# A change to a kernel

A Trainium2 kernel in raw Bass for eight cores. Each change is traced through the code before it is run; then its result is given, and at the end why.

## The reference

~~~python
import jax, jax.numpy as jnp
from jax import lax
import numpy as np
D_MODEL = 1024
BATCH = 4
SEQ = 4096
DEPTH = 2
PLE_DIM = 256
POOL_WINDOWS = (2, 4, 8, 16)
N_POOL_GROUPS = 4
POOL_WIDTH = D_MODEL
POOL_GROUP_DIM = POOL_WIDTH // N_POOL_GROUPS
SGU_WIDTH = D_MODEL
SGU_CHUNK = 128
SGU_GROUPS = 8
SGU_GROUP_DIM = SGU_WIDTH // SGU_GROUPS
N_BRANCH = 2
IN_WIDTH = POOL_WIDTH + 2 * SGU_WIDTH + N_BRANCH * D_MODEL
D_FF = 4 * D_MODEL
EPS = 1e-6
kernel_name = "hybrid_pool_sgu_gated_block"
def rmsnorm(x, g):
    xf = x.astype(jnp.float32)
    y = xf * lax.rsqrt(jnp.mean(xf * xf, axis=-1, keepdims=True) + EPS)
    return (y * g.astype(jnp.float32)).astype(x.dtype)
def layernorm(x, g, b):
    xf = x.astype(jnp.float32)
    mu = jnp.mean(xf, axis=-1, keepdims=True)
    xc = xf - mu
    y = xc * lax.rsqrt(jnp.mean(xc * xc, axis=-1, keepdims=True) + EPS)
    return (y * g.astype(jnp.float32) + b.astype(jnp.float32)).astype(x.dtype)
def pool_mixer(z, pool_w, pool_scale):
    B, S, _ = z.shape
    zf = z.astype(jnp.float32).reshape(B, S, N_POOL_GROUPS, POOL_GROUP_DIM)
    c = jnp.cumsum(zf, axis=1)
    t = jnp.arange(S)
    outs = []
    for gi, w in enumerate(POOL_WINDOWS):
        cg = c[:, :, gi]
        lagged = jnp.pad(cg, ((0, 0), (w, 0), (0, 0)))[:, :S]
        cnt = jnp.minimum(t + 1, w).astype(jnp.float32)[None, :, None]
        outs.append((cg - lagged) / cnt)
    pooled = (jnp.stack(outs, axis=2) - zf).astype(z.dtype)
    mixed = jnp.einsum('bsgc,gcd->bsgd', pooled, pool_w)
    return mixed.reshape(B, S, POOL_WIDTH) * pool_scale
def sgu_mixer(u, v, ln_g, ln_b, w_s, b_s):
    B, S, _ = v.shape
    n_chunks = S // SGU_CHUNK
    vn = layernorm(v, ln_g, ln_b).reshape(B, n_chunks, SGU_CHUNK, SGU_GROUPS, SGU_GROUP_DIM)
    causal = jnp.tril(jnp.ones((SGU_CHUNK, SGU_CHUNK), dtype=bool))
    ws = jnp.where(causal[None], w_s, jnp.zeros_like(w_s))
    mixed = jnp.einsum('hts,bcshd->bcthd', ws, vn) + b_s.T[None, None, :, :, None]
    return u * mixed.reshape(B, S, SGU_WIDTH)
def setup_inputs(seed: int = 0) -> dict:
    key = jax.random.key(seed)
    ks = jax.random.split(key, 24)
    def nrm(k, shape, scale):
        return jax.random.normal(k, shape, jnp.float32) * scale
    def gain(k, shape):
        return 1.0 + 0.05 * jax.random.normal(k, shape, jnp.float32)
    L, D = DEPTH, D_MODEL
    return {
        "x": nrm(ks[0], (BATCH, SEQ, D), 1.0),
        "p": nrm(ks[1], (DEPTH, BATCH, SEQ, PLE_DIM), 1.0),
        "pre_mix_g": gain(ks[2], (L, D)),
        "w_in": nrm(ks[3], (L, D, IN_WIDTH), D ** -0.5),
        "b_in": nrm(ks[4], (L, IN_WIDTH), 0.02),
        "pool_w": nrm(ks[5], (L, N_POOL_GROUPS, POOL_GROUP_DIM, POOL_GROUP_DIM), POOL_GROUP_DIM ** -0.5),
        "pool_scale": gain(ks[6], (L, POOL_WIDTH)),
        "sgu_ln_g": gain(ks[7], (L, SGU_WIDTH)),
        "sgu_ln_b": nrm(ks[8], (L, SGU_WIDTH), 0.02),
        "sgu_w_s": nrm(ks[9], (L, SGU_GROUPS, SGU_CHUNK, SGU_CHUNK), SGU_CHUNK ** -0.5),
        "sgu_b_s": 1.0 + 0.1 * jax.random.normal(ks[10], (L, SGU_GROUPS, SGU_CHUNK), jnp.float32),
        "w_pa": nrm(ks[11], (L, POOL_WIDTH, D), POOL_WIDTH ** -0.5),
        "w_pb": nrm(ks[12], (L, SGU_WIDTH, D), SGU_WIDTH ** -0.5),
        "w_o": nrm(ks[13], (L, D, D), D ** -0.5),
        "post_mix_g": gain(ks[14], (L, D)),
        "pre_ffn_g": gain(ks[15], (L, D)),
        "w_ff1": nrm(ks[16], (L, D, D_FF), D ** -0.5),
        "w_ff2": nrm(ks[17], (L, D_FF, D), D_FF ** -0.5),
        "post_ffn_g": gain(ks[18], (L, D)),
        "w_ple_gate": nrm(ks[19], (L, D, D), D ** -0.5),
        "w_ple_proj": nrm(ks[20], (L, PLE_DIM, D), PLE_DIM ** -0.5),
        "post_ple_g": gain(ks[21], (L, D)),
    }
def reference(x, p, pre_mix_g, w_in, b_in, pool_w, pool_scale, sgu_ln_g, sgu_ln_b, sgu_w_s,
              sgu_b_s, w_pa, w_pb, w_o, post_mix_g, pre_ffn_g, w_ff1, w_ff2, post_ffn_g,
              w_ple_gate, w_ple_proj, post_ple_g):
    B, S, D = x.shape
    for i in range(DEPTH):
        h = rmsnorm(x, pre_mix_g[i])
        proj = h @ w_in[i] + b_in[i]
        z = proj[..., :POOL_WIDTH]
        uv = jax.nn.gelu(proj[..., POOL_WIDTH:POOL_WIDTH + 2 * SGU_WIDTH])
        gates = jax.nn.sigmoid(proj[..., POOL_WIDTH + 2 * SGU_WIDTH:]).reshape(B, S, N_BRANCH, D)
        u, v = uv[..., :SGU_WIDTH], uv[..., SGU_WIDTH:]
        ya = pool_mixer(z, pool_w[i], pool_scale[i]) @ w_pa[i]
        yb = sgu_mixer(u, v, sgu_ln_g[i], sgu_ln_b[i], sgu_w_s[i], sgu_b_s[i]) @ w_pb[i]
        merged = gates[:, :, 0] * ya + gates[:, :, 1] * yb
        x = x + rmsnorm(merged @ w_o[i], post_mix_g[i])
        h = rmsnorm(x, pre_ffn_g[i])
        f = jnp.square(jax.nn.relu(h @ w_ff1[i])) @ w_ff2[i]
        x = x + rmsnorm(f, post_ffn_g[i])
        gate = jax.nn.sigmoid(x @ w_ple_gate[i])
        e = p[i] @ w_ple_proj[i]
        x = x + rmsnorm(gate * e, post_ple_g[i])
    return x
~~~

## The kernel

This version passes the check below. Parts that the changes do not touch are left out, as marked.

~~~python
import numpy as np
import concourse.bass as bass
import concourse.mybir as mybir
from contextlib import ExitStack
from concourse.bass_utils import run_bass_kernel_spmd
F32 = mybir.dt.float32
BF16 = mybir.dt.bfloat16
AF = mybir.ActivationFunctionType
ALU = mybir.AluOpType
D = 1024
L = 2
NCORES = 8
OWN = 2048
HALO = 128
NTOK = OWN + HALO
TT = 512
NTILE = 4
OWN0 = 32
COLS = OWN0 + TT
EPS = 1e-6
NBLK = 36
# ... lines 22 to 32 stand in the diff
    def __init__(self, const=False):
        self.w = None
        self.rs = []
        self.const = const
class Op:
    __slots__ = ("i", "eng", "fns", "ns", "deps", "sem", "inc", "table", "nominal", "late", "tok", "users",
                 "left", "ready", "end")
    def __init__(self, i, eng, fns, ns, deps, sem, inc, table, nominal, late):
        self.i, self.eng, self.fns, self.ns, self.deps = i, eng, fns, ns, deps
        self.sem, self.inc, self.table, self.nominal, self.late = sem, inc, table, nominal, late
# ... lines 43 to 45 left out
        self.ready = 0.0
        self.end = 0.0
class Prog:
    ENG = ("pe", "act", "dve", "pool", "sp")
# ... lines 50 to 55 left out
    def add_sem(self, key, handle):
        self.semh[key] = handle
    def _record(self, eng, fns, ns, reads, writes, sem, inc, table=None, late=0.0):
# ... lines 59 to 66 left out
        op = Op(len(self.ops), eng, fns, ns, deps, sem, inc, table, self.clock, late)
# ... lines 68 to 77 left out
    def op(self, eng, ns, fn, reads=(), writes=(), table=None, late=0.0):
        return self._record(eng, [fn], ns, reads, writes, eng, 1, table, late)
    def group(self, fns, ns, reads=(), writes=()):
        return self._record("pe", fns, ns, reads, writes, "pe", 1)
    def dma(self, eng, sem, fn, ns, reads=(), writes=()):
        return self._record(eng, [fn], ns, reads, writes, sem, 16)
    def _schedule(self):
        order = {k: [] for k in self.ENG}
# ... lines 86 to 88 left out
        for o in self.ops:
            o.left = len(o.deps)
            o.ready = 0.0
            for d in o.deps:
                d.users.append(o)
            if o.eng not in self.FREE:
# ... lines 95 to 101 stand in the diff
        while left:
            best = None
            for k in self.ENG:
                if k in self.FREE:
# ... lines 106 to 115 stand in the diff
                            x += 2500.0
                        if key is None or (x, o.i) < key:
                            pick, key = o, (x, o.i)
# ... lines 119 to 133 left out
            if k in self.FREE:
                pools[k].remove(o)
                dur = o.ns
                if o.table is not None and o.table != table:
# ... lines 138 to 143 stand in the diff
            else:
                head[k] += 1
                free[k] = t + 100.0
# ... lines 147 to 155 left out
    def build(self, final_eng, final):
        order = self._schedule()
# ... lines 158 to 162 left out
        for k in self.ENG:
            seen = {}
            q = self.q[k]
            for o in order[k]:
# ... lines 167 to 169 left out
                q.append(lambda e, fn=o.fns[-1], s=s, n=o.inc: fn(e).then_inc(s, n))
            if k == final_eng:
                self._waits(k, final, seen, q)
    def _waits(self, k, deps, seen, q):
# ... lines 174 to 182 left out
        for key, val in need.items():
            seen[key] = val
            s = self.semh[key]
            q.append(lambda e, s=s, val=val: e.wait_ge(s, val))
def R(n, const=False):
    return [Res(const) for _ in range(n)]
def act_ns(n, psum, ptrs=0):
    return (136.0 if psum else 190.0) + 0.833 * n + 93.0 * ptrs
def dve_ns(n, psum, rate=1.0):
    return (115.0 if psum else 185.0) + 1.042 * n / rate
def build_nc():
    nc = bass.Bass("TRN2", target_bir_lowering=False)
    xT = nc.dram_tensor("xT", [128, 8, NTOK], F32, kind="ExternalInput").ap()
# ... lines 196 to 202 left out
    P = Prog()
    with ExitStack() as es:
        def sb(name, shape, dt):
            return es.enter_context(nc.sbuf_tensor(name, shape, dt))
# ... lines 207 to 210 left out
        CPACK = sb("CPACK", [128, NCONST], F32)
        CV = CPACK[:, 0:L * 64]
        BIN = CPACK[:, L * 64:L * 96]
        CM = CPACK[:, L * 96:L * 96 + 128]
        PC = CPACK[:, L * 96 + 128:NCONST]
# ... lines 216 to 234 stand in the diff
                n = "AB"[s]
                self.xoff = 16 if s == 0 else 32
                self.X = sb("X" + n, [128, 8, COLS - self.xoff], F32)
# ... lines 238 to 244 left out
                both = sb("U56" + n, [128, 8 * (2 * COLS - self.off[5] - self.off[6])], BF16)
                w5 = 8 * (COLS - self.off[5])
                for i in range(7):
                    if i == 5:
                        self.U.append(both[:, 0:w5])
                    elif i == 6:
                        self.U.append(both[:, w5:w5 + 8 * (COLS - self.off[6])])
                    else:
# ... lines 253 to 262 stand in the diff
                for key in ("x", "o", "p", "e0", "e1"):
                    P.add_sem(key + n, es.enter_context(nc.semaphore("s_" + key + n)))
            def u(self, i, c, a, b):
                w = COLS - self.off[i]
                o = self.off[i]
                return self.U[i][:, c * w + a - o: c * w + b - o]
            def rr(self, i, b0, b1):
                cb = self.cb[i]
                return self.rU[i][b0 // cb: (b1 - 1) // cb + 1]
            def flat(self, i, b0, n, dt=F32):
                ap = self.U[i][:, b0 // 2: b0 // 2 + n * (2 if dt == F32 else 1)]
                return ap.bitcast(F32) if dt == F32 else ap
# ... lines 275 to 288 left out
        SA, SB = Stream(0), Stream(1)
# ... lines 290 to 301 left out
        def tmp():
            t = tmn[0]
            tmn[0] = (t + 1) % 3
            return t
# ... lines 306 to 311 left out
        def ps(bks, cbl):
            w = cbl[0][1]
            if len(bks) == 1:
                return PS[:, bks[0], 0:w]
            return PS[:, bks[0]:bks[0] + 2, 0:w]
        def sv(ap, cbl):
            return ap if len(cbl) == 1 else ap.rearrange("p (b w) -> p b w", b=2)
        stream = [(l, j) for _ in range(NTILE // 2) for l in range(L) for j in range(NBLK)]
        wstate = {"issued": 0, "cons": 0}
        def w_issue(behind=()):
            i = wstate["issued"]
            if i >= len(stream):
                return
            l, j = stream[i]
            b = i % NWBUF
            n = 2048 if j in SHORT_BLKS else BLK
            P.dma("pool", "w%d" % b,
                  lambda e: e.dma_start(out=WB[:, b, 0:n], in_=wst[l, j, :, 0:n]), 1.6 * n, reads=list(behind), writes=[rW[b]])
            wstate["issued"] += 1
        def w_take(n):
            i = wstate["cons"]
            wstate["cons"] += n
            return [(i + j) % NWBUF for j in range(n)]
        def cv(l, vi, c):
            col = (l * 8 + vi) * 8 + c
            return CV[:, col:col + 1]
        P.dma("sp", "cst", lambda e: e.dma_start(out=CPACK[:], in_=cpack_d), 700.0, writes=[rC])
# ... lines 339 to 363 stand in the diff
                i = 5 + h
                o = S.off[i]
# ... lines 366 to 371 stand in the diff
            P.dma("sp", "ws", lambda e: e.dma_start(out=wsf, in_=wsT_d[:, l * 1024:(l + 1) * 1024]), 3000.0, writes=rwsf)
# ... lines 373 to 382 stand in the diff
                    PS[:, bk[0], :], ONEF[:], wsf[:, hh * 512:(hh + 1) * 512], start=True, stop=True)],
                    4 * 512 * NS_COL, reads=[rOne] + rwsf, writes=[rPS[bk[0]]])
                for h4 in range(4):
# ... lines 386 to 418 left out
        class Pass:
# ... lines 420 to 472 left out
            def fm(self, b, rhs, rrhs, nk, evac, cbl=None, fis=range(4), kstride=512, kouter=False, perk=False,
# ... lines 474 to 495 left out
                for idx, fi in enumerate(fis):
# ... lines 497 to 506 left out
                    if after is not None:
                        after(fi)
                    yield
            def h(self, k, a, b):
# ... lines 511 to 531 stand in the diff
                o = S.zoff
                base = za if self.halo else 16
                col = l * 32 + fc
# ... lines 535 to 537 left out
                P.op("act", act_ns(zb - za, True, 1), lambda e: e.activation(
                    out=sv(zt[:, za - o: zb - o], self.zcbs), in_=ps(bks, self.zcbs), func=AF.Identity,
                    bias=BIN[:, col:col + 1]), reads=[rPS[bk] for bk in bks] + [rC], writes=rz)
# ... lines 541 to 573 left out
            def chunks(self):
                return ([-1] if (self.halo and self.l == 0) else []) + [0, 1, 2, 3]
            def v_stage(self, bs):
                S, l = self.S, self.l
                for c in self.chunks():
                    for half in range(2):
# ... lines 580 to 585 left out
                        else:
# ... lines 587 to 589 left out
                            rd = S.rU[0]
# ... lines 591 to 602 left out
                            out=ST[:, s, half, :], in_=o), reads=rv, writes=[rST[s]])
                        yield
                    P.op("dve", 150.0, lambda e, c=c, s=s: e.bn_aggr(
# ... lines 606 to 623 stand in the diff
                    else:
                        src, rs = self.vt(c)
# ... lines 626 to 646 stand in the diff
                n = b - a
                bf = BF[:, h * 128:(h + 1) * 128]
                if n == 512:
# ... lines 650 to 668 left out
            def sgu_head(self, h):
                S = self.S
                bk = banks(1)[0]
                fns = [lambda e, c=c: e.matmul(
                    PS[:, bk, c * 128:(c + 1) * 128], S.flat(2, c * 2048 + h * 256, 128, BF16),
# ... lines 674 to 683 stand in the diff
                    fns = []
                    for cc in range(2):
                        for bk, (c0, w) in zip(bks, self.cbs):
# ... lines 687 to 692 left out
                    rp = [rPS[bk] for bk in bks]
# ... lines 694 to 698 left out
                    else:
                        P.op("act", act_ns(self.n, True, 1), lambda e, bks=bks, gi=gi, out=out: e.activation(
                            out=out, in_=ps(bks, self.cbs), func=AF.Identity, scale=cv(l, V_PSCALE, gi)),
                            reads=rp + [rC], writes=[S.rU[0][gi]])
# ... lines 703 to 732 stand in the diff
                rp = [rPS[bk] for bk in bks]
                o, ro = S.f(units, oc, a, b)
                P.op("act", act_ns(self.n, True), lambda e: e.activation(
                    out=sv(self.sq(oc, a, b), self.cbs), in_=ps(bks, self.cbs), func=AF.Square),
                    reads=rp, writes=self.rsq(oc) + rp)
                if oc % 2:
                    P.op("act", act_ns(self.n, True, 1), lambda e: e.activation(
                        out=sv(o, self.cbs), in_=ps(bks, self.cbs), func=AF.Identity, scale=cv(l, vi, oc)),
                        reads=rp + [rC], writes=ro)
                else:
# ... lines 743 to 755 stand in the diff
                bks = tail_ones(self.sq, self.rsq, self.cbs)
                rsqrt_of(S.rb(a, b), S.rRB, bks, self.cbs)
# ... lines 758 to 785 left out
            def post_mix(self):
                self.norm()
# ... lines 788 to 809 stand in the diff
                for dc in range(8):
                    P.op("act", act_ns(self.n, False), lambda e, dc=dc: e.activation(
                        out=self.sq(dc, a, b), in_=S.x(dc, a, b), func=AF.Square), reads=[S.rX[dc]], writes=self.rsq(dc))
            def ffn_eps2(self):
# ... lines 814 to 816 left out
                rp = [rPS[bk] for bk in bks]
                P.op("dve", dve_ns(self.n, True), lambda e: e.tensor_scalar(
                    out=sv(S.rb(a, b), self.cbs), in0=ps(bks, self.cbs), scalar1=1.0 / D, scalar2=EPS,
                    op0=ALU.mult, op1=ALU.add), reads=rp, writes=[S.rRB])
# ... lines 821 to 827 stand in the diff
                    return S.u(u, c, c0, c1)
# ... lines 829 to 840 stand in the diff
                bks = tail_ones(self.sq, self.rsq, self.cbs)
                rb_ = S.rb(a, b)
# ... lines 843 to 849 left out
            def load_p(self):
                S = self.S
                a, b = self.r
                c0 = HALO + self.t * TT - (OWN0 - a)
                P.dma("pool", "pA" if S.s == 0 else "pB", lambda e: e.dma_start(
                    out=S.PB[:, :, 0:self.n], in_=pT[self.l, :, :, c0:c0 + self.n]), 1500.0, writes=[S.rPB])
# ... lines 856 to 862 stand in the diff
                        tb = tmp()
                        gate[fi] = tb
                        t = TMP[:, tb, 0:self.n]
                        P.op("act", act_ns(self.n, True), lambda e: e.activation(
                            out=sv(t, self.cbs), in_=ps(bks, self.cbs), func=AF.Sigmoid),
                            reads=[rPS[bk] for bk in bks], writes=[rTMP[tb]], table="sigmoid")
                    def after(fi, half=half, gate=gate):
                        oc = half * 4 + fi
                        tb = gate[fi]
                        t = TMP[:, tb, 0:self.n]
                        bks = banks(len(self.cbs))
                        rp = [rPS[bk] for bk in bks]
# ... lines 875 to 880 left out
                        P.op("dve", dve_ns(self.n, True), lambda e: e.tensor_tensor(
                            out=sv(o, self.cbs), in0=ps(bks, self.cbs), in1=sv(t, self.cbs), op=ALU.mult),
                            reads=rp + [rTMP[tb]], writes=ro)
# ... lines 884 to 894 stand in the diff
                def ev(fi, bks):
                    pend.append((fi, bks))
                for _ in self.fm(blk, lambda k, c0, c1: S.u(2, k, c0, c1), lambda k: [S.rU[2][k]], 8, ev, kouter=True):
                    while pend:
                        fi, bks = pend.pop(0)
                        evac(fi, bks)
                        after(fi)
                    yield
            def post_ple(self):
# ... lines 904 to 911 left out
        stores = []
        def w_done(S, n=1):
# ... lines 914 to 1011 stand in the diff
        prev.post_ple()
        P.build("sp", stores)
        with nc.Block() as block:
            @block.tensor
            def _(e):
# ... lines 1017 to 1019 left out
            def _(e):
# ... lines 1021 to 1023 left out
            def _(e):
# ... lines 1025 to 1027 left out
            def _(e):
# ... lines 1029 to 1031 left out
            def _(e):
# ... lines 1033 to 1037 left out
def _blk_k512(W, col0):
    K = W.shape[0]
    return W[:, col0:col0 + 512].reshape(K // 128, 128, 512).transpose(1, 0, 2).reshape(128, -1)
def _build_wstream(inp):
# ... lines 1042 to 1051 stand in the diff
        for j in range(8):
            ws[l, 17 + j] = _blk_k512(inp["w_ff1"][l], j * 512)
        w2 = inp["w_ff2"][l]
# ... lines 1055 to 1062 stand in the diff
    x, p = inp["x"], inp["p"]
    B, S, _ = x.shape
    wst = _build_wstream(inp)
# ... lines 1066 to 1074 left out
        for gi, c0 in enumerate((0, 1024, 3072, 4096)):
# ... lines 1076 to 1083 left out
        b, half = c // 2, c % 2
# ... lines 1085 to 1105 left out
    inp = {k: np.asarray(v, dtype=np.float32) for k, v in inputs.items()}
    B, S, _ = inp["x"].shape
# ... lines 1108 to 1114 left out
        b, half = c // 2, c % 2
# ... lines 1116 to 1118 left out
~~~

## The check

Each version is built for the chip and then run in the instruction-level simulator with its race detector on. The run must end, and the outputs must be finite and agree with the reference within bounds. A version can fail by a data race, a semaphore race, a deadlock, NaN or inf, wrong values, a read of memory that it has not written, or a refusal by the build. The simulator fills memory that was never written with NaN and refuses most reads of bytes that still belong to an earlier tile.

## Change 1, to the kernel above

~~~diff
--- before.py
+++ after.py
@@ -22,11 +22,13 @@
 NCONST = L * 96 + 128 + 80
 NWBUF = 4
 BLK = 4096
+SHORT_POOLW, SHORT_PROJ = 10, 34
 V_PREMIX, V_POSTMIX, V_PREFFN, V_POSTFFN, V_POSTPLE, V_PSCALE, V_LNG, V_LNB = range(8)
 POOL_WINDOWS = (2, 4, 8, 16)
-SHORT_BLKS = (10, 33)
+SHORT_BLKS = (SHORT_POOLW, SHORT_PROJ)
 SEM_NS = 90.0
 TABLE_NS = 1300.0
+HOLD_NS = 400.0
 NS_COL = 0.417
 class Res:
     __slots__ = ("w", "rs", "const")
@@ -95,7 +97,7 @@
                 queue[o.eng].append(o)
         head = {k: 0 for k in self.ENG}
         free = {k: 0.0 for k in self.ENG}
-        table = None
+        table, table_end = None, 0.0
         dma_free = 0.0
         pools = {k: [o for o in self.ops if o.eng == k and o.left == 0] for k in self.FREE}
         left = len(self.ops)
@@ -106,10 +108,14 @@
                     ps = pools[k]
                     if not ps:
                         continue
-                    t = max(free[k], min(o.ready for o in ps))
+                    def may(o):
+                        if o.table is None or o.table == table:
+                            return o.ready
+                        return max(o.ready, table_end + HOLD_NS)
+                    t = max(free[k], min(may(o) for o in ps))
                     pick, key = None, None
                     for o in ps:
-                        if o.ready > t:
+                        if may(o) > t:
                             continue
                         x = o.nominal + o.late
                         if o.table is not None and o.table != table:
@@ -138,6 +144,8 @@
                     dur += TABLE_NS
                     table = o.table
                 free[k] = o.end = t + dur
+                if o.table is not None:
+                    table_end = o.end
             elif k == "pe":
                 head[k] += 1
                 free[k] = o.end = t + o.ns
@@ -216,19 +224,24 @@
         ONEB = sb("ONEB", [128, 128], BF16)
         ONEF = sb("ONEF", [128, 128], F32)
         EPSC = sb("EPSC", [128, 1], F32)
+        EPSD = sb("EPSD", [128, 1], F32)
         TMP = sb("TMP", [128, 3, 528], F32)
         S1 = sb("S1", [128, COLS], F32)
         S2 = sb("S2", [128, COLS], F32)
         ZH = sb("ZH", [128, L, 8, 16], F32)
         T16 = sb("T16", [128, 16], F32)
         ST = sb("ST", [128, 2, 2, 6], F32)
+        MVA = sb("MVA", [128, 2, 5, 2], F32)
+        RSTD = sb("RSTD", [128, 2, 5], F32)
+        NMR = sb("NMR", [128, 2, 5], F32)
         PS = es.enter_context(nc.psum_tensor("PS", [128, 8, 512], F32))
-        for key in Prog.ENG + ("cst", "bv", "ws", "bs", "xh") + tuple("w%d" % i for i in range(NWBUF)):
+        for key in Prog.ENG + ("cst", "bv", "ws", "bs", "xh", "f0", "f1", "f2", "f3") + tuple("w%d" % i for i in range(NWBUF)):
             P.add_sem(key, es.enter_context(nc.semaphore("s_" + key)))
         rW, rPS, rTMP, rST = R(NWBUF), R(8), R(3), R(2)
         rBF, rWSB, rVB2, rS1, rS2, rT16 = (Res() for _ in range(6))
         rZH = [R(8) for _ in range(L)]
         rC, rOne = Res(), Res()
+        rRSTD, rNMR = Res(), Res()
         class Stream:
             def __init__(self, s):
                 self.s = s
@@ -253,10 +266,8 @@
                         self.U.append(sb("U%d%s" % (i, n), [128, 8 * (COLS - self.off[i])], BF16)[:, :])
                 self.RB = sb("RB" + n, [128, COLS - self.xoff], F32)
                 self.rRB = Res()
-                self.MVA = sb("MVA" + n, [128, 5, 2], F32)
-                self.RSTD = sb("RSTD" + n, [128, 5], F32)
-                self.NMR = sb("NMR" + n, [128, 5], F32)
-                self.rMV, self.rRSTD, self.rNMR = R(5), Res(), Res()
+                self.MVA, self.RSTD, self.NMR = MVA[:, s, :, :], RSTD[:, s, :], NMR[:, s, :]
+                self.rMV = R(5)
                 self.zoff = 0 if s == 0 else 16
                 self.zslots = 4 if s == 0 else 3
                 self.zn = 0
@@ -339,25 +350,36 @@
         P.op("dve", 100.0, lambda e: e.memset(ONEB[:], 1.0), writes=[rOne])
         P.op("dve", 100.0, lambda e: e.memset(ONEF[:], 1.0), writes=[rOne])
         P.op("dve", 100.0, lambda e: e.memset(EPSC[:], EPS), writes=[rOne])
+        P.op("act", 200.0, lambda e: e.activation(out=EPSD[:], in_=EPSC[:], func=AF.Ln), reads=[rOne], writes=[Res()], table="ln")
         rC.const = rOne.const = True
         XH = SA.flat(5, 0, 1024).rearrange("p (c t) -> p c t", c=8)
         rXH = SA.rr(5, 0, 4096)
-        HH = SA.flat(3, 0, 1024, BF16).rearrange("p (c t) -> p c t", c=8)
-        rHH = SA.rr(3, 0, 2048)
+        HH = SA.flat(2, 4224, 1024, BF16).rearrange("p (c t) -> p c t", c=8)
+        rHH = SA.rr(2, 4224, 6272)
         SQH = SA.flat(3, 2112, 1024, BF16).rearrange("p (c t) -> p c t", c=8)
         rSQH = SA.rr(3, 2112, 4160)
         RBH = SA.flat(3, 4224, 128)
         rRBH = SA.rr(3, 4224, 4736)
-        NTH = SA.flat(4, 0, 1024, BF16)
-        rNTH = SA.rr(4, 0, 2048)
-        VTH = SA.flat(4, 2112, 1024)
-        rVTH = SA.rr(4, 2112, 6208)
+        NTH = SA.flat(1, 4224, 1024, BF16)
+        rNTH = SA.rr(1, 4224, 6272)
+        VTH = SA.flat(4, 4224, 1024)
+        rVTH = SA.rr(4, 4224, 8320)
         def load_x(S, t):
             a = OWN0 if t else 16
             c0 = HALO + t * TT - (OWN0 - a)
             n = COLS - a
             P.dma("sp", "xA" if S.s == 0 else "xB", lambda e: e.dma_start(
                 out=S.X[:, :, a - S.xoff: COLS - S.xoff], in_=xT[:, :, c0:c0 + n]), 12000.0, writes=S.rX)
+        def load_first():
+            for d in range(4):
+                P.dma("sp", "f%d" % d, lambda e, d=d: e.dma_start(
+                    out=SA.X[:, 2 * d:2 * d + 2, :], in_=xT[:, 2 * d:2 * d + 2, HALO - 16:HALO + TT]), 2000.0,
+                    writes=SA.rX[2 * d:2 * d + 2])
+            P.dma("sp", "xh", lambda e: e.dma_start(out=XH, in_=xT[:, :, 0:HALO]), 2000.0, writes=rXH)
+            w_issue(SA.rX[4:6])
+            load_x(SB, 1)
+            for _ in range(NWBUF - 1):
+                w_issue(rXH)
         def load_x_early(S, t):
             c0 = HALO + t * TT
             for h in range(2):
@@ -366,6 +388,7 @@
                 ap = S.U[i][:, :].bitcast(F32).rearrange("p (c t) -> p c t", c=4)
                 P.dma("sp", "e%d" % h + "AB"[S.s], lambda e, h=h, ap=ap, o=o: e.dma_start(
                     out=ap[:, :, OWN0 - o: COLS - o], in_=xT[:, 4 * h:4 * h + 4, c0:c0 + TT]), 6000.0, writes=S.rU[i])
+        rw = [None]
         def sgu_setup(l, S, unit, b0):
             wsf = S.flat(unit, b0, 1024)
             rwsf = S.rr(unit, b0, b0 + 4096)
@@ -373,10 +396,13 @@
             P.dma("sp", "bs", lambda e: e.dma_start(out=BF[:], in_=bsbc_d[:, l * 1024:(l + 1) * 1024]), 3000.0,
                   writes=[rBF])
             w3 = wsf.rearrange("p (h t) -> p h t", h=8)
+            rw[0] = (wsf, rwsf)
             P.op("dve", dve_ns(1024, False), lambda e: e.tensor_tensor(
                 out=w3, in0=w3, in1=CM.unsqueeze(1).broadcast_to([128, 8, 128]), op=ALU.mult),
                 reads=[rC] + rwsf, writes=rwsf)
             P.op("dve", dve_ns(1024, False, 2), lambda e: e.tensor_copy(out=WSB[:], in_=wsf), reads=rwsf, writes=[rWSB])
+        def sgu_setup2(l):
+            wsf, rwsf = rw[0]
             for hh in range(2):
                 bk = banks(1)
                 P.group([lambda e, bk=bk, hh=hh: e.matmul(
@@ -511,21 +537,16 @@
                 return self.S.u(0, k, a, b)
             def rh(self, k):
                 return [self.S.rU[0][k]]
-            def z_stage(self, bs):
-                S, l = self.S, self.l
-                za, zb = self.zr
-                for half in range(2):
-                    def evac(fi, bks, half=half):
-                        fc = half * 4 + fi
-                        slot = S.zn % S.zslots
-                        S.zn += 1
-                        w = COLS - S.zoff
-                        b0 = slot * w * 4
-                        zt = S.flat(6, b0, w)
-                        rz = S.rr(6, b0, b0 + w * 4)
-                        self.pool_chunk(fc, zt, rz, bks)
-                    yield from self.fm(bs[half], self.h, self.rh, 8, evac, cbl=self.zcbs, kouter=(half == 0))
-                    w_done(S)
+            def z_half(self, b, half):
+                S = self.S
+                def evac(fi, bks):
+                    slot = S.zn % S.zslots
+                    S.zn += 1
+                    w = COLS - S.zoff
+                    b0 = slot * w * 4
+                    self.pool_chunk(half * 4 + fi, S.flat(6, b0, w), S.rr(6, b0, b0 + w * 4), bks)
+                yield from self.fm(b, self.h, self.rh, 8, evac, cbl=self.zcbs)
+                w_done(S)
             def pool_chunk(self, fc, zt, rz, bks):
                 S, l = self.S, self.l
                 za, zb = self.zr
@@ -606,18 +627,8 @@
                         out=S.MVA[:, c + 1, :], in_=ST[:, s, :, :].rearrange("p a b -> p (a b)")),
                         reads=[rST[s]], writes=[S.rMV[c + 1]])
                 w_done(S, 2)
-            def v_norm(self):
-                S = self.S
-                c0 = self.chunks()[0] + 1
-                P.op("act", 300.0, lambda e: e.activation(
-                    out=S.RSTD[:, c0:5], in_=S.MVA[:, c0:5, 1], func=AF.Ln, bias=EPSC[:, 0:1], scale=1.0),
-                    reads=S.rMV[c0:] + [rOne], writes=[S.rRSTD], table="ln")
-                P.op("act", 210.0, lambda e: e.activation(
-                    out=S.RSTD[:, c0:5], in_=S.RSTD[:, c0:5], func=AF.Exp, scale=-0.5),
-                    reads=[S.rRSTD], writes=[S.rRSTD], table="ln")
-                P.op("dve", 100.0, lambda e: e.scalar_tensor_tensor(
-                    out=S.NMR[:, c0:5], in0=S.MVA[:, c0:5, 0], scalar=-1.0, in1=S.RSTD[:, c0:5],
-                    op0=ALU.mult, op1=ALU.mult), reads=S.rMV[c0:] + [S.rRSTD], writes=[S.rNMR])
+            def v_normed(self):
+                S = self.S
                 for c in self.chunks():
                     if c < 0:
                         src, rs, dst, rd = VTH, rVTH, NTH, rNTH
@@ -626,21 +637,26 @@
                         dst, rd = S.flat(2, c * 2048, 1024, BF16), S.rr(2, c * 2048, c * 2048 + 2048)
                     P.op("act", act_ns(1024, False, 2), lambda e, c=c, src=src, dst=dst: e.activation(
                         out=dst, in_=src, func=AF.Identity, scale=S.RSTD[:, c + 1:c + 2], bias=S.NMR[:, c + 1:c + 2]),
-                        reads=rs + [S.rRSTD, S.rNMR], writes=rd)
-            def in_stage(self, bs, unit, func, table, bcol, after=None):
+                        reads=rs + [rRSTD, rNMR], writes=rd)
+            def in_half(self, b, unit, func, table, bcol, half, after=None):
                 S, l = self.S, self.l
-                a, b = self.r
-                for half in range(2):
-                    def evac(fi, bks, half=half):
-                        fc = half * 4 + fi
-                        col = l * 32 + bcol + fc
-                        P.op("act", act_ns(self.n, True, 1), lambda e: e.activation(
-                            out=sv(S.u(unit, fc, a, b), self.cbs), in_=ps(bks, self.cbs), func=func,
-                            bias=BIN[:, col:col + 1]), reads=[rPS[bk] for bk in bks] + [rC], writes=[S.rU[unit][fc]],
-                            table=table)
-                    af = None if after is None else (lambda fi, half=half: after(half * 4 + fi))
-                    yield from self.fm(bs[half], self.h, self.rh, 8, evac, after=af)
-                    w_done(S)
+                x0, x1 = self.r
+                def evac(fi, bks):
+                    fc = half * 4 + fi
+                    col = l * 32 + bcol + fc
+                    P.op("act", act_ns(self.n, True, 1), lambda e: e.activation(
+                        out=sv(S.u(unit, fc, x0, x1), self.cbs), in_=ps(bks, self.cbs), func=func,
+                        bias=BIN[:, col:col + 1]), reads=[rPS[bk] for bk in bks] + [rC], writes=[S.rU[unit][fc]],
+                        table=table)
+                yield from self.fm(b, self.h, self.rh, 8, evac, kouter=(unit == 3 and half == 0), after=after)
+                w_done(S)
+            def u_half(self, b, half):
+                return self.in_half(b, 3, AF.Gelu_apprx_tanh, "gelu", 8, half)
+            def ga_half(self, b, half):
+                return self.in_half(b, 4, AF.Sigmoid, "sigmoid", 16, half)
+            def gb_half(self, b, half):
+                return self.in_half(b, 5, AF.Sigmoid, "sigmoid", 24, half,
+                                    after=lambda fi: self.sgu_head(half * 4 + fi))
             def sgu_gate(self, h, src, rs, a, b):
                 S, l = self.S, self.l
                 tb = tmp()
@@ -674,10 +690,9 @@
                     WSB[:, h * 128:(h + 1) * 128], start=True, stop=True) for c in range(4)]
                 P.group(fns, 512 * NS_COL, reads=S.rU[2] + [rWSB], writes=[rPS[bk]])
                 self.sgu_gate(h, PS[:, bk, 0:512], [rPS[bk]], OWN0, COLS)
-            def pa_stage(self, bs):
+            def pm_stage(self, b4):
                 S, l = self.S, self.l
                 a, b = self.r
-                b4 = bs[0]
                 for gi in range(8):
                     g, dh = gi // 2, gi % 2
                     bks = banks(len(self.cbs))
@@ -703,30 +718,32 @@
                     if gi % 4 == 3:
                         yield
                 w_done(S)
-                for half in range(2):
-                    def evac(fi, bks, half=half):
-                        oc = half * 4 + fi
-                        P.op("dve", dve_ns(self.n, True), lambda e: e.tensor_tensor(
-                            out=sv(S.u(4, oc, a, b), self.cbs), in0=ps(bks, self.cbs), in1=sv(S.u(4, oc, a, b), self.cbs),
-                            op=ALU.mult), reads=[rPS[bk] for bk in bks] + [S.rU[4][oc]], writes=[S.rU[4][oc]])
-                    yield from self.fm(bs[1 + half], self.h, self.rh, 8, evac, perk=(half == 0))
-                    w_done(S)
-            def pb_stage(self, bs):
+            def pa_half(self, blk, half):
                 S = self.S
                 a, b = self.r
-                for half in range(2):
-                    def evac(fi, bks, half=half):
-                        oc = half * 4 + fi
-                        gb = S.u(5, oc, a, b)
-                        P.op("dve", dve_ns(self.n, True), lambda e: e.tensor_tensor(
-                            out=sv(gb, self.cbs), in0=ps(bks, self.cbs), in1=sv(gb, self.cbs), op=ALU.mult),
-                            reads=[rPS[bk] for bk in bks] + [S.rU[5][oc]], writes=[S.rU[5][oc]])
-                        P.op("dve", dve_ns(self.n, False, 2), lambda e: e.tensor_tensor(
-                            out=gb, in0=gb, in1=S.u(4, oc, a, b), op=ALU.add),
-                            reads=[S.rU[5][oc], S.rU[4][oc]], writes=[S.rU[5][oc]])
-                    yield from self.fm(bs[half], lambda k, c0, c1: S.u(3, k, c0, c1), lambda k: [S.rU[3][k]], 8, evac,
-                                       perk=(half == 0))
-                    w_done(S)
+                def evac(fi, bks):
+                    oc = half * 4 + fi
+                    ga = sv(S.u(4, oc, a, b), self.cbs)
+                    P.op("dve", dve_ns(self.n, True), lambda e: e.tensor_tensor(
+                        out=ga, in0=ps(bks, self.cbs), in1=ga, op=ALU.mult),
+                        reads=[rPS[bk] for bk in bks] + [S.rU[4][oc]], writes=[S.rU[4][oc]])
+                yield from self.fm(blk, self.h, self.rh, 8, evac, perk=(half == 0))
+                w_done(S)
+            def pb_half(self, blk, half):
+                S = self.S
+                a, b = self.r
+                def evac(fi, bks):
+                    oc = half * 4 + fi
+                    gb = S.u(5, oc, a, b)
+                    P.op("dve", dve_ns(self.n, True), lambda e: e.tensor_tensor(
+                        out=sv(gb, self.cbs), in0=ps(bks, self.cbs), in1=sv(gb, self.cbs), op=ALU.mult),
+                        reads=[rPS[bk] for bk in bks] + [S.rU[5][oc]], writes=[S.rU[5][oc]])
+                    P.op("dve", dve_ns(self.n, False, 2), lambda e: e.tensor_tensor(
+                        out=gb, in0=gb, in1=S.u(4, oc, a, b), op=ALU.add),
+                        reads=[S.rU[5][oc], S.rU[4][oc]], writes=[S.rU[5][oc]])
+                yield from self.fm(blk, lambda k, c0, c1: S.u(3, k, c0, c1), lambda k: [S.rU[3][k]], 8, evac,
+                                   perk=(half == 0))
+                w_done(S)
             def evac_O(self, units, oc, bks, vi):
                 S, l = self.S, self.l
                 a, b = self.r
@@ -743,13 +760,12 @@
                     P.op("dve", dve_ns(self.n, True), lambda e: e.tensor_scalar(
                         out=sv(o, self.cbs), in0=ps(bks, self.cbs), scalar1=cv(l, vi, oc), scalar2=None, op0=ALU.mult),
                         reads=rp + [rC], writes=ro)
-            def o_stage(self, bs):
-                S = self.S
-                for half in range(2):
-                    yield from self.fm(bs[half], lambda k, c0, c1: S.u(5, k, c0, c1), lambda k: [S.rU[5][k]], 8,
-                                       lambda fi, bks, half=half: self.evac_O((2, 3), half * 4 + fi, bks, V_POSTMIX),
-                                       perk=(half == 0))
-                    w_done(S)
+            def o_half(self, blk, half):
+                S = self.S
+                yield from self.fm(blk, lambda k, c0, c1: S.u(5, k, c0, c1), lambda k: [S.rU[5][k]], 8,
+                                   lambda fi, bks: self.evac_O((2, 3), half * 4 + fi, bks, V_POSTMIX),
+                                   kouter=(half == 0))
+                w_done(S)
             def norm(self):
                 S = self.S
                 a, b = self.r
@@ -788,22 +804,21 @@
                 self.residual((2, 3), hunit=0, hvi=V_PREFFN)
             def acts(self, k):
                 return 2 + k // 8, k % 8
-            def ff1_stage(self, bs, first):
+            def ff1_block(self, blk, j):
                 S = self.S
                 a, b = self.r
-                for i, blk in enumerate(bs):
-                    def evac(fi, bks, i=i):
-                        u, c = self.acts((first + i) * 4 + fi)
-                        tb = tmp()
-                        t = TMP[:, tb, 0:self.n]
-                        rp = [rPS[bk] for bk in bks]
-                        P.op("act", act_ns(self.n, True), lambda e: e.activation(
-                            out=sv(t, self.cbs), in_=ps(bks, self.cbs), func=AF.Relu), reads=rp, writes=[rTMP[tb]])
-                        P.op("dve", dve_ns(self.n, True), lambda e: e.tensor_tensor(
-                            out=sv(S.u(u, c, a, b), self.cbs), in0=ps(bks, self.cbs), in1=sv(t, self.cbs), op=ALU.mult),
-                            reads=rp + [rTMP[tb]], writes=[S.rU[u][c]])
-                    yield from self.fm(blk, self.h, self.rh, 8, evac, kouter=(first + i == 0))
-                    w_done(S)
+                def evac(fi, bks):
+                    u, c = self.acts(j * 4 + fi)
+                    tb = tmp()
+                    t = TMP[:, tb, 0:self.n]
+                    rp = [rPS[bk] for bk in bks]
+                    P.op("act", act_ns(self.n, True), lambda e: e.activation(
+                        out=sv(t, self.cbs), in_=ps(bks, self.cbs), func=AF.Relu), reads=rp, writes=[rTMP[tb]])
+                    P.op("dve", dve_ns(self.n, True), lambda e: e.tensor_tensor(
+                        out=sv(S.u(u, c, a, b), self.cbs), in0=ps(bks, self.cbs), in1=sv(t, self.cbs), op=ALU.mult),
+                        reads=rp + [rTMP[tb]], writes=[S.rU[u][c]])
+                yield from self.fm(blk, self.h, self.rh, 8, evac, kouter=(j == 0))
+                w_done(S)
             def ffn_eps(self):
                 S = self.S
                 a, b = self.r
@@ -821,7 +836,7 @@
                 P.op("dve", dve_ns(self.n, False), lambda e: e.scalar_tensor_tensor(
                     out=S.rb(a, b), in0=S.rb(a, b), scalar=EPS, in1=S.rb(a, b), op0=ALU.mult, op1=ALU.mult),
                     reads=[S.rRB], writes=[S.rRB])
-            def ff2_stage(self, bs, first):
+            def ff2_block(self, blk, j):
                 S = self.S
                 def rhs(k, c0, c1):
                     u, c = self.acts(k)
@@ -829,12 +844,9 @@
                 def rrhs(k):
                     u, c = self.acts(k)
                     return [S.rU[u][c]]
-                for i, blk in enumerate(bs):
-                    j = first + i
-                    yield from self.fm(blk, rhs, rrhs, 32,
-                                       lambda fi, bks, j=j: self.evac_O((6, 0), j, bks, V_POSTFFN),
-                                       fis=[0], kstride=128)
-                    w_done(S)
+                yield from self.fm(blk, rhs, rrhs, 32, lambda fi, bks: self.evac_O((6, 0), j, bks, V_POSTFFN),
+                                   fis=[0], kstride=128)
+                w_done(S)
             def post_ffn(self):
                 S = self.S
                 a, b = self.r
@@ -856,7 +868,7 @@
             def ple_stage(self, bs):
                 S = self.S
                 a, b = self.r
-                bp = bs[0]
+                bp = bs[1]
                 for half in range(2):
                     gate = {}
                     def evac(fi, bks, half=half, gate=gate):
@@ -884,11 +896,12 @@
                         P.op("act", act_ns(self.n, False), lambda e: e.activation(
                             out=self.sq(oc, a, b), in_=o, func=AF.Square), reads=ro, writes=self.rsq(oc))
                     if half == 0:
-                        yield from self.ple_first(bs[1], evac, after)
+                        yield from self.ple_first(bs[0], evac, after)
+                        w_done(S)
                     else:
                         yield from self.fm(bs[2], lambda k, c0, c1: S.u(2, k, c0, c1), lambda k: [S.rU[2][k]], 8, evac,
                                            after=after)
-                w_done(S, 3)
+                w_done(S, 2)
             def ple_first(self, blk, evac, after):
                 S = self.S
                 pend = []
@@ -914,98 +927,86 @@
             if S.s == 1:
                 for _ in range(n):
                     w_issue()
-        def run(gen, inserts=()):
+        def run(gens, inserts=()):
             ins = sorted(inserts, key=lambda x: x[0])
             i = 0
-            for _ in gen:
-                while ins and ins[0][0] <= i:
-                    ins.pop(0)[1]()
-                i += 1
+            for gen in gens:
+                for _ in gen:
+                    while ins and ins[0][0] <= i:
+                        ins.pop(0)[1]()
+                    i += 1
             for _, fn in ins:
                 fn()
-        load_x(SA, 0)
-        P.dma("sp", "xh", lambda e: e.dma_start(out=XH, in_=xT[:, :, 0:HALO]), 3000.0, writes=rXH)
-        w_issue()
-        load_x(SB, 1)
-        for _ in range(NWBUF - 1):
-            w_issue(SA.rX)
-        sgu_setup_at = (SB, 5, 0)
+        def v_norm():
+            P.op("act", 300.0, lambda e: e.activation(
+                out=RSTD[:], in_=MVA[:, :, :, 1], func=AF.Ln, bias=EPSC[:, 0:1], scale=1.0),
+                reads=SA.rMV + SB.rMV + [rOne], writes=[rRSTD], table="ln")
+            P.op("act", 210.0, lambda e: e.activation(out=RSTD[:], in_=RSTD[:], func=AF.Exp, scale=-0.5),
+                 reads=[rRSTD], writes=[rRSTD], table="ln")
+            P.op("dve", 100.0, lambda e: e.scalar_tensor_tensor(
+                out=NMR[:], in0=MVA[:, :, :, 0], scalar=-1.0, in1=RSTD[:], op0=ALU.mult, op1=ALU.mult),
+                reads=SA.rMV + SB.rMV + [rRSTD], writes=[rNMR])
+        P.op("dve", 60.0, lambda e: e.memset(MVA[:], 1.0), writes=SA.rMV + SB.rMV)
+        load_first()
         first = Pass(SA, 0, 0)
-        first.halo_norm()
         first.premix_squares()
         first.premix_norm()
+        first.halo_norm()
         bias_setup()
+        sgu_setup(0, SA, 2, 0)
         prev = None
         for st in range(NTILE // 2):
             for l in range(L):
                 A, B = Pass(SA, st, l), Pass(SB, st, l)
                 nxt = (st, 1) if l == 0 else ((st + 1, 0) if st + 1 < NTILE // 2 else None)
-                bs = w_take(2)
-                ins = []
+                def both(n, gens, ia=(), ib=()):
+                    bs = w_take(n)
+                    run(gens(A, bs), ia)
+                    run(gens(B, bs), ib)
+                ia = []
                 if prev is not None:
-                    ins.append((0, prev.post_ple))
-                ins.append((0 if prev is None else 6, B.premix_squares))
-                ins.append((2 if prev is None else 7, B.premix_norm))
-                if prev is None:
-                    ins.append((5, lambda: sgu_setup(0, *sgu_setup_at)))
-                run(A.z_stage(bs), ins)
+                    ia.append((0, prev.post_ple))
+                ia += [(4 if prev is None else 0, B.premix_squares), (6 if prev is None else 9, B.premix_norm),
+                       (10, lambda: sgu_setup2(l))]
+                both(3, lambda T, w: [T.u_half(w[0], 0), T.u_half(w[1], 1), T.z_half(w[2], 0)], ia)
                 if prev is not None and prev.last:
                     load_x(SB, B.t)
-                run(B.z_stage(bs))
-                bs = w_take(2)
-                run(A.v_stage(bs))
-                run(B.v_stage(bs))
-                A.v_norm()
-                B.v_norm()
-                bs = w_take(2)
-                run(A.in_stage(bs, 3, AF.Gelu_apprx_tanh, "gelu", 8))
+                bs = w_take(3)
+                run([A.v_stage(bs), A.ga_half(bs[2], 0)])
+                run([B.v_stage(bs)])
+                v_norm()
+                A.v_normed()
+                B.v_normed()
+                run([B.ga_half(bs[2], 0)])
                 if st == 0 and l == 0:
                     A.sgu_halo()
-                run(B.in_stage(bs, 3, AF.Gelu_apprx_tanh, "gelu", 8))
-                bs = w_take(2)
-                run(A.in_stage(bs, 4, AF.Sigmoid, "sigmoid", 16, after=A.sgu_head))
-                run(B.in_stage(bs, 4, AF.Sigmoid, "sigmoid", 16, after=B.sgu_head))
-                bs = w_take(2)
-                run(A.in_stage(bs, 5, AF.Sigmoid, "sigmoid", 24))
-                run(B.in_stage(bs, 5, AF.Sigmoid, "sigmoid", 24))
-                bs = w_take(3)
-                run(A.pa_stage(bs))
-                run(B.pa_stage(bs))
-                bs = w_take(2)
-                run(A.pb_stage(bs))
-                run(B.pb_stage(bs))
-                bs = w_take(2)
-                run(A.o_stage(bs))
-                run(B.o_stage(bs), [(0, A.post_mix)])
-                for j in range(0, 8, 2):
-                    bs = w_take(2)
-                    ia, ib = [], []
-                    if j == 0:
-                        ia = [(0, B.post_mix), (3, A.ffn_eps)]
-                        ib = [(0, A.ffn_eps2)]
-                        A.load_p()
-                        B.load_p()
-                    elif j == 2:
-                        ia = [(0, B.ffn_eps), (5, B.ffn_eps2)]
-                    run(A.ff1_stage(bs, j), ia)
-                    run(B.ff1_stage(bs, j), ib)
-                for j in range(0, 8, 2):
-                    bs = w_take(2)
-                    run(A.ff2_stage(bs, j))
-                    run(B.ff2_stage(bs, j), [(0, A.post_ffn)] if j == 6 else [])
-                if nxt is not None:
-                    sgu_setup(nxt[1], SA, 0, 4 * SA.cb[0])
+                both(3, lambda T, w: [T.z_half(w[0], 1), T.ga_half(w[1], 1), T.gb_half(w[2], 0)])
+                both(3, lambda T, w: [T.gb_half(w[0], 1), T.pm_stage(w[1]), T.pa_half(w[2], 0)])
+                both(2, lambda T, w: [T.pa_half(w[0], 1), T.pb_half(w[1], 0)])
+                both(3, lambda T, w: [T.pb_half(w[0], 1), T.o_half(w[1], 0), T.o_half(w[2], 1)],
+                     (), [(0, A.post_mix)])
+                both(3, lambda T, w: [T.ff1_block(w[j], j) for j in range(3)],
+                     [(0, B.post_mix), (4, A.ffn_eps), (11, A.ffn_eps2)], [(4, B.ffn_eps)])
+                A.load_p()
+                B.load_p()
+                both(3, lambda T, w: [T.ff1_block(w[j], 3 + j) for j in range(3)], [(1, B.ffn_eps2)])
+                both(2, lambda T, w: [T.ff1_block(w[j], 6 + j) for j in range(2)])
+                both(2, lambda T, w: [T.ff2_block(w[j], j) for j in range(2)])
+                both(3, lambda T, w: [T.ff2_block(w[j], 2 + j) for j in range(3)])
+                both(3, lambda T, w: [T.ff2_block(w[j], 5 + j) for j in range(3)], (), [(0, A.post_ffn)])
                 bs = w_take(3)
                 if nxt is not None and A.last:
                     load_x_early(SA, 2 * nxt[0])
-                run(A.ple_stage(bs), [(0, B.post_ffn)])
+                run([A.ple_stage(bs)], [(0, B.post_ffn)])
+                if nxt is not None:
+                    sgu_setup(nxt[1], SA, 2, 0)
                 if nxt is not None and B.last:
                     load_x_early(SB, 2 * nxt[0] + 1)
                 ins = [(0, A.post_ple)]
                 if nxt is not None:
                     NA = Pass(SA, *nxt)
-                    ins += [(4, NA.premix_squares), (7, NA.premix_norm)]
-                run(B.ple_stage(bs), ins)
+                    ins += [(0, NA.premix_squares), (7, NA.premix_norm)]
+                run([B.ple_stage(bs)], ins)
                 if nxt is not None and A.last:
                     load_x(SA, 2 * nxt[0])
                 prev = B
@@ -1042,10 +1043,10 @@
     ws = np.zeros((L, NBLK, 128, BLK), np.float32)
     for l in range(L):
         w_in = inp["w_in"][l]
-        order = [0, 512, 2048, 2560, 1024, 1536, 3072, 3584, 4096, 4608]
+        order = [1024, 1536, 0, 2048, 2560, 3072, 512, 3584, 4096, 4608]
         for j, c0 in enumerate(order):
             ws[l, j] = _blk_k512(w_in, c0)
-        ws[l, 10, :, :2048] = inp["pool_w"][l].reshape(4, 2, 128, 256).transpose(2, 0, 1, 3).reshape(128, 2048)
+        ws[l, SHORT_POOLW, :, :2048] = inp["pool_w"][l].reshape(4, 2, 128, 256).transpose(2, 0, 1, 3).reshape(128, 2048)
         for i, name in enumerate(("w_pa", "w_pb", "w_o")):
             for half in range(2):
                 ws[l, 11 + 2 * i + half] = _blk_k512(inp[name][l], half * 512)
@@ -1055,8 +1056,8 @@
         for j in range(8):
             ws[l, 25 + j] = w2[:, j * 128:(j + 1) * 128].reshape(32, 128, 128).transpose(1, 0, 2).reshape(128, BLK)
         for half in range(2):
-            ws[l, 34 + half] = _blk_k512(inp["w_ple_gate"][l], half * 512)
-        ws[l, 33, :, :2048] = inp["w_ple_proj"][l].reshape(2, 128, 1024).transpose(1, 0, 2).reshape(128, 2048)
+            ws[l, 33 + 2 * half] = _blk_k512(inp["w_ple_gate"][l], half * 512)
+        ws[l, SHORT_PROJ, :, :2048] = inp["w_ple_proj"][l].reshape(2, 128, 1024).transpose(1, 0, 2).reshape(128, 2048)
     return ws
 _NC_CACHE = {}
 def make_in_maps(inp):
~~~

### Trace

1. Hunks, in order.
- Constants: `SHORT_PROJ` 34 (was 33), `HOLD_NS`.
- `_schedule`: `table_end` and `may(o)` delay table switches.
- Buffers: new `EPSD`; `MVA/RSTD/NMR` shared by both streams; semaphores f0..f3.
- Setup: a warm-up Ln; HH to unit 2 at 4224, NTH to unit 1 at 4224, VTH to unit 4 at 4224; `load_first`.
- `sgu_setup` split, with `sgu_setup2` later.
- Stages split into halves; `sgu_head` moves under gb; `o_half` uses kouter; v_norm is joint.
- Main loop: new interleave and `w_take` sizes. Host: new weight order.

2. Scheduler. Can a turn find no pick? `t` is at least the minimum of `may(o)`, so the operation giving that minimum satisfies `may(o) <= t`. Operations leave only when their dependencies are done, so the order stays topological. Holding time changes order, not dependencies.

3. Weight stream. Host order: 0 u0, 1 u1, 2 z0, 3 v0, 4 v1, 5 ga0, 6 z1, 7 ga1, 8 gb0, 9 gb1, 10 pool_w, 11–12 pa, 13–14 pb, 15–16 o, 17–24 ff1, 25–32 ff2, 33 gate0, 34 proj, 35 gate1. Takes: (0,1,2) u0 u1 z0; (3,4,5) v v ga0; (6,7,8) z1 ga1 gb0; (9,10,11) gb1 pm pa0; (12,13) pa1 pb0; (14,15,16) pb1 o0 o1; ff1 3+3+2; ff2 2+3+3; ple 3 with `bp = bs[1]` = 34. The sum is 36 = NBLK. The short copies are 10 and 34, both holding 2048 columns. Every block meets its consumer.

4. Slots. Four are issued first. Group one uses blocks 0–2; B's three `w_done` calls issue 4, 5, 6 into slots 0, 1, 2. Group two uses 3, 4, 5, already recorded; `w_done(S, 2)` issues 7 and 8 into slots 3 and 0, whose v blocks both streams have read, and ga issues 9 into slot 1. In ple, one release follows gate0 and two follow the end, so proj stays through both halves. The issue count stays four ahead, and `writes=[rW[b]]` carries the slot reuse.

5. First loads. `SA.X` is 528 wide; `HALO - 16:HALO + TT` is 112:640, 528 columns. Four DMAs cover chunks 0–7, each on its own semaphore, used once. That matters because two in-flight DMAs on one semaphore can satisfy a wait early, as the Trainium skill's DMA page says. The pool DMAs "read" rX[4:6] and rXH, which adds waits on sp loads that wait for nothing later.

6. Warm-up Ln reads EPSC under `rOne`, whose last writer is that memset. ln(1e-6) is finite, and nothing reads EPSD.

7. Shared statistics. Is a slot of MVA read unwritten? B has no chunk -1, so slot [1][0] is never aggregated; `memset(MVA[:], 1.0)` writes it, recorded before any bn_aggr. Later A passes leave slot [0][0] at its first value, finite. Shapes are [128,2,5] throughout. `v_norm` reads both rMV lists after both v stages are recorded, and each `v_normed` reads rRSTD and rNMR. In the next layer the Ln writes rRSTD behind those readers.

8. Unit geometry. `both` holds units 5 and 6; zt takes 4 slots × 544 × 4 = 8704 bytes in SA's unit 6. The off table is left out; 4224 = 4 × 1056 suits offset 16 for SA's units 1 and 4, the column where A's range begins.

9. HH. Unit 2 bytes 4224..6272. The new `sgu_setup(0, SA, 2, 0)` takes 0..4096, which is disjoint. `v_normed` overwrites unit 2 only after v_stage has read HH. The old home, unit 3, is now written by u before v, so the move is needed.

10. VTH and NTH. `A.ga_half(bs[2], 0)` writes unit 4 chunks 0–3, bytes 0..4224, while VTH sits at 4224..8320. ga chunks 4–7 come in the third group, after `v_normed` read VTH. NTH takes unit 1 chunks 4–5; the first z half fills pooled chunks 0–3, and the second is recorded after `A.sgu_halo()`. The pooled output line is left out, but the half split matches.

11. v tiles. Do earlier u, z and ga0 collide with them? `vt` is left out. h occupies unit 0 and pooled data unit 1; the old HH (unit 3) and NTH/VTH (unit 4) were live with the v tiles, leaving the joined units 5/6. z0 finishes with unit 6 before v, z1 returns after `v_normed`, and gb writes unit 5 later. Any overlap there is ordered through Res.

12. wsf lifetime. `rw` keeps wsf until `sgu_setup2` at insertion 10, or the flush at the end of that run. In between, A writes u to unit 3, z to 6 and pooled data to 1; unit 2 is first overwritten by `v_normed`. For the next layer, setup is recorded after `A.ple_stage`, which reads unit 2, so the DMA waits for those readers. WSB and BF were last used by sgu gating in gb, long before.

13. h lifetime. `pm_stage` overwrites unit 0. In the fourth group each stream runs gb1, then pm, then pa0, so the last use of h precedes it. `sgu_head(half * 4 + fi)` finishes unit 3 before pb reads it. pb0 uses unit 4 chunks 0–3, already multiplied by pa0. o writes units 2 and 3 after pb1 has read 3.

14. PSUM with kouter. Could an inserted norm claim a pending bank? B's o run has A.post_mix at index 0, inside `pb_half(…, 1)`, not kouter. At ff1 index 0 B.post_mix stands as before; ffn_eps moved from 3 to 4. In u0, post_ple at 0 replaces the same insertion into the kouter z half. The body of `fm` is left out, but no new insertion lands in a kouter half.

15. RB, sq and X. A.ffn_eps (4) and ffn_eps2 (11) precede ff2's sq writes; B.ffn_eps2 comes at index 1 of the next group, also before. The stable sort keeps post_ple ahead of premix_squares at 0. `load_x(SB, B.t)` follows prev.post_ple and precedes B.post_mix.

16. Space: the moved statistics total 160 bytes before and after; EPSD adds 4 bytes of payload. The full sum cannot be formed.

17. Weighing: no fault followed to an end. The riskiest new access is NTH in unit 1 beside live pooled chunks, closed by z1 being recorded after `A.sgu_halo()`, with an unseen offset as remaining doubt. A pass is forecast.

Verdict before the run: it passes the check (chance of passing: 82 in 100).

### Result

The version passed the check. It also gave the right result on a Trainium2 chip.

## Why change 1 passed

A near version gave wrong values:

~~~text
output 0 (4, 4096, 1024): relative error 1.954e-01 (under 2e-2 is asked for); farthest at (0, 21, 603): -5.935133934020996 for 0.5690561532974243
~~~

From that version to this one:

~~~diff
--- before.py
+++ after.py
@@ -355,14 +355,14 @@
         XH = SA.flat(5, 0, 1024).rearrange("p (c t) -> p c t", c=8)
         rXH = SA.rr(5, 0, 4096)
-        HH = SA.flat(3, 0, 1024, BF16).rearrange("p (c t) -> p c t", c=8)
-        rHH = SA.rr(3, 0, 2048)
+        HH = SA.flat(2, 4224, 1024, BF16).rearrange("p (c t) -> p c t", c=8)
+        rHH = SA.rr(2, 4224, 6272)
         SQH = SA.flat(3, 2112, 1024, BF16).rearrange("p (c t) -> p c t", c=8)
         rSQH = SA.rr(3, 2112, 4160)
         RBH = SA.flat(3, 4224, 128)
         rRBH = SA.rr(3, 4224, 4736)
-        NTH = SA.flat(4, 0, 1024, BF16)
-        rNTH = SA.rr(4, 0, 2048)
-        VTH = SA.flat(4, 2112, 1024)
-        rVTH = SA.rr(4, 2112, 6208)
+        NTH = SA.flat(1, 4224, 1024, BF16)
+        rNTH = SA.rr(1, 4224, 6272)
+        VTH = SA.flat(4, 4224, 1024)
+        rVTH = SA.rr(4, 4224, 8320)
         def load_x(S, t):
             a = OWN0 if t else 16
~~~

The riskiest point is reused unit memory across the new order. `A.ga_half(bs[2], 0)` now runs before `A.v_normed()`, and both u halves run before `v_stage`. `NTH = SA.flat(1, 4224, 1024, BF16)`, `VTH = SA.flat(4, 4224, 1024)` and `HH = SA.flat(2, 4224, 1024, BF16)` keep the halo data clear.

In the near version NTH sat at unit 4 bytes 0..2048. There ga0 had already put gate chunks 0 and 1 (1056 bytes each, the stride implied by the offsets), and `v_normed` overwrote their first 2048 bytes. VTH at 2112..6208 lost its first 2112 bytes to gate chunks 2 and 3. HH at unit 3 bytes 0..2048 was overwritten by u chunks 0 and 1. Res tracking orders such accesses but does not keep the old value, hence finite wrong values and no race.

The message names position 21 of batch 0. Spoiled halo rows can reach own positions 0..14 at most, through layer 1's 16-wide pool, so position 21 points to the overwritten gates; HH and VTH separately: not run. The rule, a value must survive until its last recorded read, comes from the code. In the version before the change the old places were safe: u followed the v norm, and ga followed `A.sgu_halo()`.

The trace in hindsight. The forecast was right. Steps 9 and 10 decided it: HH away from the u writes, VTH above ga0's bytes, and NTH released by `A.sgu_halo()` before z1.

Step 14 is false in "no new insertion lands in a kouter half": `B.premix_squares`, once `prev` is set, moved from 6 to 0, inside `u_half(w[0], 0)`, which has kouter, and `NA.premix_squares` moved from 4 to 0, inside `ple_first`, also kouter. By name it computes squares; its body is left out. The other numbers recount correctly.

Step 11's place for the v tiles was an inference from left-out `vt`. Steps 8, 10 and 14 leaned on the left-out off table, pooled output and `fm`. The pass settles those doubts for this version.

To carry over. When stages are reordered over hand-placed scratch in shared units, list for each scratch value its write and last read in the new recorded order, and check every stage now between them, and every live value its write covers, against the byte range.
